# A change to a kernel

A Trainium2 kernel in Tile for eight cores. Each change is traced through the code before it is run; then its result is given, and at the end why.

## The inputs

From the reference program:

~~~python
D_MODEL = 2048
BATCH = 1
SEQ = 512
DEPTH = 1
GRID_W = 64
CTX_LEN = 256
HG_HEADS = 8
HG_DK = 128
HG_DV = 128
HG_WIDTH = HG_HEADS * HG_DV
HG_CHUNK = 32
ATT_HEADS = 8
ATT_KV_HEADS = 2
HEAD_DIM = 128
ATT_WIDTH = ATT_HEADS * HEAD_DIM
WINDOW = 128
ATT_BLOCK = 128
ROPE_THETA = 10000.0
D_MIX = HG_WIDTH + ATT_WIDTH
HG_COLS = 3 * HG_HEADS * HG_DK + 2 * HG_HEADS * HG_DV
ATT_COLS = (ATT_HEADS + 2 * ATT_KV_HEADS) * HEAD_DIM
IN_COLS = HG_COLS + ATT_COLS
D_FF = ((8 * D_MODEL + 3 * 256 - 1) // (3 * 256)) * 256
N_MOD = 6
RMS_EPS = 1e-6
NEG_INF = -1e30
LB_SLACK = 1.0
kernel_name = "hymba_style_hgrn2_window_gqa_dit_block"
_drawn_inputs = setup_float32
def setup_float32(seed: int = 0) -> dict:
    key = jax.random.key(0)
    ks = jax.random.split(key, 17)
    nrm = lambda k, shape, s: s * jax.random.normal(k, shape, jnp.float32)
    hg_lb = nrm(ks[9], (DEPTH + 1, 2, HG_HEADS * HG_DK), 0.1).at[DEPTH].add(LB_SLACK)
    return {
        "x": nrm(ks[0], (BATCH, SEQ, D_MODEL), 1.0),
        "c": nrm(ks[1], (BATCH, D_MODEL), 1.0),
        "ctx": nrm(ks[2], (BATCH, CTX_LEN, D_MODEL), 1.0),
        "c_ctx": nrm(ks[3], (D_MODEL,), 1.0),
        "w_mod": nrm(ks[4], (DEPTH, D_MODEL, N_MOD * D_MODEL), 0.5 * D_MODEL ** -0.5),
        "b_mod": nrm(ks[5], (DEPTH, N_MOD * D_MODEL), 0.01),
        "norm_mix_g": 1.0 + nrm(ks[6], (DEPTH, D_MODEL), 0.05),
        "norm_ffn_g": 1.0 + nrm(ks[7], (DEPTH, D_MODEL), 0.05),
        "w_in": nrm(ks[8], (DEPTH, D_MODEL, IN_COLS), D_MODEL ** -0.5),
        "hg_lb": hg_lb,
        "hg_norm_g": 1.0 + nrm(ks[10], (DEPTH, HG_DV), 0.05),
        "q_norm_g": 1.0 + nrm(ks[11], (DEPTH, HEAD_DIM), 0.05),
        "k_norm_g": 1.0 + nrm(ks[12], (DEPTH, HEAD_DIM), 0.05),
        "attn_sink": nrm(ks[13], (DEPTH, ATT_HEADS), 1.0),
        "w_out": nrm(ks[14], (DEPTH, D_MIX, D_MODEL), D_MIX ** -0.5),
        "w_gate_up": nrm(ks[15], (DEPTH, D_MODEL, 2 * D_FF), D_MODEL ** -0.5),
        "w_down": nrm(ks[16], (DEPTH, D_FF, D_MODEL), D_FF ** -0.5),
    }
def setup_float32(seed=0):
    import zlib
    import numpy as np
    out = dict(_drawn_inputs(seed))
    spreads = {}
    factors = {'ctx': 4.188,
     'b_mod': 5.477,
     'norm_mix_g': 5.85,
     'norm_ffn_g': 3.647,
     'hg_norm_g': 6.611,
     'q_norm_g': 8.0,
     'k_norm_g': 8.0,
     'attn_sink': 8.0}
    for name, (base, spread) in spreads.items():
        noise = np.random.default_rng([zlib.crc32(name.encode()), seed]).standard_normal(out[name].shape)
        drawn = base * np.exp(spread * noise) if base else spread * noise
        out[name] = __import__('jax').numpy.asarray(drawn.astype(out[name].dtype))
    for name, factor in factors.items():
        out[name] = (out[name] * factor).astype(out[name].dtype)
    return out
def setup_inputs():
    return {k: jnp.asarray(v).astype(jnp.bfloat16) for k, v in setup_float32(0).items()}
~~~

## The kernel

This version passes the check below. Parts that the changes do not touch are left out, as marked.

~~~python
import numpy as np
import concourse.bass as bass
from concourse import mybir
BF = mybir.dt.bfloat16
F32 = mybir.dt.float32
U8 = mybir.dt.uint8
ALU = mybir.AluOpType
ACTF = mybir.ActivationFunctionType
AX = mybir.AxisListType.X
ALL = [list(range(8))]
EPS = 1e-6
def input_shard_spec():
    a = ("core_a", "core_b", "hbm")
    return {
        "ctx": (None, a, None),
        "hg_lb": (None, None, a),
        "attn_sink": (None, a),
        "w_out": (None, None, a),
        "w_down": (None, None, a),
    }
def _rope_table():
    p = np.arange(128)
    inv = 10000.0 ** (-np.arange(32, dtype=np.float64) / 32)
    row = np.stack([2 * n + p // 64 for n in range(4)], 1)[:, :, None] * inv
    col = (p % 64)[:, None] * inv
    parts = [np.cos(row), np.sin(row), -np.sin(row)]
    cparts = [np.cos(col), np.sin(col), -np.sin(col)]
    t = np.concatenate([a.reshape(128, 128) for a in parts] + cparts, 1)
    return np.ascontiguousarray(t.astype(np.float32))
def _ropek_table():
    inv = 10000.0 ** (-np.arange(32, dtype=np.float64) / 32)
    out = np.zeros((8, 96, 2, 2, 2, 32))
    out[:, :, 0] = 1.0
    for r in range(8):
        for p in range(64):
            for b, pos in enumerate((r, p)):
                out[r, p, 0, b, :, :] = np.cos(pos * inv)
                out[r, p, 1, b, 0] = -np.sin(pos * inv)
                out[r, p, 1, b, 1] = np.sin(pos * inv)
    return np.ascontiguousarray(out.reshape(768, 256).astype(np.float32))
def _consts():
    i = np.arange(128)
    s, t = i[:, None], i[None, :]
    same = (s // 64) == (t // 64)
    mf = (same & (s <= t)).astype(np.uint8)
    mb = (same & (s >= t)).astype(np.uint8)
    m = np.concatenate([np.tile(mf, (1, 4)), np.tile(mb, (1, 4))], 1)
    ident = (s == t).astype(np.float32)
    left = np.where(t >= s, 0.0, -1e30)
    right = np.where(t <= s, 0.0, -1e30)
    c = np.concatenate([ident, left, right], 1).astype(np.float32)
    return np.ascontiguousarray(m), np.ascontiguousarray(c)
def kernel(tc, ins, outs):
# ... lines 54 to 67 left out
    wd_d = ins["w_down"][0]
    bmod = ins["b_mod"][0]
    from contextlib import ExitStack
    with ExitStack() as st:
        E = st.enter_context
        big = E(tc.tile_pool(name="big", bufs=1))
        sm = E(tc.tile_pool(name="sm", bufs=1))
        K = 1024
        def B(name, shape, dt, off, **kw):
            return big.tile(shape, dt, name=name, offset=int(off), **kw)
        def R2(name, shape, dt, off):
            return big.tile(shape, dt, name=name, tag="r_" + name, bufs=2, offset=int(off))
        def S2(name, shape, dt):
            return sm.tile(shape, dt, name=name, tag="s_" + name, bufs=2)
# ... lines 82 to 90 left out
        HB = 104 * K
# ... lines 92 to 99 left out
        CG = B("CG", [128, 4, 2, 2, 32], F32, HB + 37 * K)
        SG = B("SG", [128, 4, 2, 2, 32], F32, HB + 39 * K)
# ... lines 102 to 104 left out
        x1g_all = [B("x1ga0", [128, 8, 2, 258], BF, 153 * K), B("x1ga1", [128, 8, 2, 256], BF, 162 * K)]
# ... lines 106 to 109 left out
        wC = B("wC", [128, 16, 256], BF, 8 * K)
# ... lines 111 to 113 left out
        EN = mybir.EngineType
# ... lines 115 to 118 left out
        cc_in = sm.tile([128, 2, 16], BF, name="cc_in")
        nc.scalar.dma_start(cc_in[:, 0, :], ins["c"][0].rearrange("(p j) -> p j", p=128))
        nc.scalar.dma_start(cc_in[:, 1, :], ins["c_ctx"].rearrange("(p j) -> p j", p=128))
        identf = sm.tile([128, 128], F32, name="identf")
        nc.scalar.dma_start(identf[:], cst_d[:, 0:128])
        def wmload(chunk):
            t = big.tile([128, 16, 256], BF, name=f"wm{chunk}", tag="wm", bufs=3, offset=80 * K)
            nc.sync.dma_start(t[:], wmod[:, :, bass.ds(pid * 256 + chunk * 2048, 256)])
            return t
        def wload(g):
            o = pid * 128 + col_src[g]
            dst = Wf[:, g] if g < 2 else Wi[:] if g == 2 else Waq[:] if g == 3 else Wqg[:, g - 4]
            nc.sync.dma_start(dst, win[:, :, bass.ds(o, 128)])
        scr = sm.tile([1, 32], BF, name="scr")
        scr32 = sm.tile([1, 32], F32, name="scr32")
        ngate = [0]
        def gate(ap):
            k_ = ngate[0]
            ngate[0] += 1
            dst = scr if ap.dtype == BF else scr32
            nc.sync.dma_start(dst[0:1, k_:k_ + 1], ap)
# ... lines 140 to 142 left out
        rows = sm.tile([32, 128], BF, name="rows")
# ... lines 144 to 150 left out
        ident = sm.tile([128, 128], BF, name="ident")
        nc.vector.tensor_copy(ident[:], identf[:])
        ones_r = sm.tile([128, 1], BF, name="ones_r")
        nc.vector.memset(ones_r[:], 1.0)
        one_row = sm.tile([1, 128], BF, name="one_row")
        nc.vector.memset(one_row[:], 1.0)
        mhalf = sm.tile([128, 1], F32, name="mhalf")
        nc.vector.memset(mhalf[:], -0.5)
        modall = sm.tile([128, 8, 2, 2, 2], F32, name="modall")
        mymod = sm.tile([128, 2, 2, 2], F32, name="mymod")
        shf_all = sm.tile([128, 8, 2], BF, name="shf_all")
        shf_my = sm.tile([128, 2], BF, name="shf_my")
        ssq_all = [sm.tile([128, 8, 2], F32, name=f"ssqa{h}") for h in range(2)]
        ps1 = E(tc.tile_pool(name="ps1", bufs=1, space=bass.MemoryType.PSUM))
        PB = 2048
        def mm(shape=[128, 512], name="mm"):
            return ps1.tile(shape, F32, name=name, tag="mm", bufs=2, offset=2 * PB)
        def tr(shape, name="tr", dt=BF):
            return ps1.tile(shape, dt, name=name, tag="tr", bufs=2, offset=0)
# ... lines 170 to 174 left out
        S = cc1.sems
        nsem = [0]
        def ag(dst, src, pat, cc=None, sems=None, a2a=False):
            if cc is None:
                sem = S[nsem[0]]
                nsem[0] += 1
                cc = cc1
            else:
                sem = sems.pop(0)
            cc.remote_dma_broadcast_einops(dst, src, remote_sem=sem, **{"rearrange" if a2a else "repeat": pat})
            cc.wait_inc(sem, 16, acquire=[dst])
        def POW(ap, p=128, f=1):
            nc.gpsimd.tensor_tensor(ap, ap, mhalf[0:p, :].broadcast_to((p, f)), op=ALU.pow)
        junk = B("junk", [96, 2048], BF, 36 * K)
        ssx = sm.tile([96, 1], F32, name="ssx")
        nc.scalar.activation(junk[:], xs[:], ACTF.Square, accum_out=ssx[:])
        rx = sm.tile([96, 1], F32, name="rx")
        nc.vector.tensor_scalar(rx[:], ssx[:], 1.0 / 2048, EPS, op0=ALU.mult, op1=ALU.add)
        POW(rx[:], 96)
        sct = sm.tile([128, 2, 16], F32, name="sct")
        nc.scalar.activation(sct[:], cc_in[:], ACTF.Tanh, scale=0.5)
        scc = sm.tile([128, 2, 16], BF, name="scc")
# ... lines 197 to 213 left out
        cols = sm.tile([128, 32], F32, name="cols")
# ... lines 215 to 228 left out
        AB = sm.tile([128, 2, 2], F32, name="AB")
        lbt = sm.tile([128, 4], F32, name="lbt")
# ... lines 231 to 234 left out
        hng = sm.tile([128, 1], F32, name="hng")
# ... lines 236 to 238 left out
        rope = sm.tile([128, 480], F32, name="rope")
        nc.sync.dma_start(rope[:], rope_d[:, :])
        kt = sm.tile([96, 2, 2, 2, 32], F32, name="kt")
        nc.sync.dma_start(kt[:].rearrange("p a b w f -> p (a b w f)"), ropek_d[bass.ds(pid * 96, 96), :])
        gb = sm.tile([128, 2, 128], BF, name="gb")
# ... lines 244 to 249 left out
        msk = sm.tile([128, 2, 512], U8, name="msk")
        nc.sync.dma_start(msk[:], msk_d[:, :].rearrange("p (a b) -> p a b", a=2))
        mbf = sm.tile([128, 2, 128], F32, name="mbf")
        nc.sync.dma_start(mbf[:], cst_d[:, 128:384].rearrange("p (a b) -> p a b", a=2))
        sink = sm.tile([128, 1], BF, name="sink")
        nc.sync.dma_start(sink[:], ins["attn_sink"][0:1, 0:1].broadcast_to((128, 1)))
        wload(4)
        GUC = pid * 704
        def guload(dst, col, n):
            nc.sync.dma_start(dst, wgu_d[:, :, bass.ds(GUC + col, n)])
        nc.gpsimd.memset(scm[:], 0.0)
# ... lines 261 to 269 left out
        gbf = sm.tile([128, 128], F32, name="gbf")
# ... lines 271 to 284 left out
        def modul(dst, src, j, lc, on_act):
            R, h = j // 2, j % 2
            o_ = dst[:, j, :].rearrange("p (r t) -> p r t", r=8)
            if on_act:
                nc.scalar.activation(o_, src[:, :, j, :], ACTF.Identity, scale=modall[:, R, h, 0, lc:lc + 1], bias=modall[:, R, h, 1, lc:lc + 1])
            else:
                nc.vector.tensor_scalar(o_, src[:, :, j, :], modall[:, R, h, 0, lc:lc + 1], modall[:, R, h, 1, lc:lc + 1], op0=ALU.mult, op1=ALU.add)
        with tc.manual_schedule(engines={EN.Activation}):
# ... lines 293 to 297 left out
            for d in range(2):
# ... lines 299 to 303 left out
                for j in range(16):
                    nc.tensor.matmul(fl[:], Wf[:, d, j, :], hTl[:, j, :], start=(j == 0), stop=(j == 15))
                nc.scalar.activation(tt[:, d, 256:768] if d == 0 else tt[:, d, 0:512], fl[:], ACTF.Tanh, scale=0.5)
            for d in range(2):
                nc.scalar.activation(lf[:, d, :], tt[:, d, :], ACTF.Ln, scale=AB[:, 0, d:d + 1], bias=AB[:, 1, d:d + 1])
            for d in range(2):
                nc.vector.tensor_tensor_scan(pc[:, d, 1:769], lf[:, d, :], lf[:, d, :], 0.0, op0=ALU.add, op1=ALU.bypass)
        def rope_mul(src, cg, sg_, n, p):
            ra = R2("ra", [128, 2, 2, 2, 32], F32, 68 * K)
            rb = R2("rb", [128, 2, 2, 2, 32], F32, 70 * K)
            pv = src.rearrange("p q (b w f) -> p q b w f", b=2, w=2)
            nc.vector.tensor_tensor(ra[0:p], pv, cg, op=ALU.mult)
            for w in range(2):
                nc.vector.tensor_tensor(rb[0:p, :, :, w, :], pv[:, :, :, 1 - w, :], sg_[:, :, :, w, :], op=ALU.mult)
            return ra, rb
        pkv = mm([96, 4, 128], name="pkv")
        for j in range(16):
            nc.tensor.matmul(pkv[:].rearrange("p a b -> p (a b)"), hown[:, j, :], Wkv[j // 8][:, j % 8, :], start=(j == 0), stop=(j == 15))
        ssk = sm.tile([96, 2], F32, name="ssk")
# ... lines 323 to 327 left out
        for d in range(2):
            nc.gpsimd.tensor_scalar(tt[:, d, :], tt[:, d, :], -1.0, AB[:, 0, d:d + 1], op0=ALU.add, op1=ALU.mult)
        nsink = sm.tile([128, 2], F32, name="nsink")
        nc.gpsimd.tensor_scalar(nsink[:, 0:1], sink[:], -1.0, None, op0=ALU.mult)
        nc.gpsimd.tensor_copy(nsink[:, 1:2], sink[:])
        mbias = sm.tile([128, 2, 128], BF, name="mbias")
        nc.gpsimd.tensor_copy(mbias[:], mbf[:])
        kvb = B("kvb", [96, 4, 128], BF, HB + 32 * K)
        nc.scalar.copy(kvb[:, 2:4, :], pkv[:, 2:4, :])
        rak, rbk = rope_mul(pkv[:, 0:2, :], kt[:, None, 0].broadcast_to((96, 2, 2, 2, 32)), kt[:, None, 1].broadcast_to((96, 2, 2, 2, 32)), 2, 96)
        qrk = R2("qr", [128, 2, 128], F32, 72 * K)
# ... lines 339 to 342 left out
        for q in range(4):
            nc.tensor.transpose(pkt[:, q, :], kvb[:, q, :], ident[0:96, 0:96])
        kvs = B("kvs", [128, 8, 2, 96], BF, 75 * K)
        pkt_v = pkt[:].rearrange("p (w h) t -> p h w t", h=2)
# ... lines 347 to 349 left out
        wload(5)
        gate(kvs[0:1, 0, 0, 0:1])
        wm_gm = wmload(2)
        wm_sf = wmload(4)
        xown = sm.tile([128, 4, 256], BF, name="xown")
        nc.sync.dma_start(xown[:], x[:, bass.ds(pid * 256, 256)].rearrange("(n p) c -> p n c", p=128))
        brow = sm.tile([1, 256], BF, name="brow")
        nc.sync.dma_start(brow[:], bmod[bass.ds(pid * 256 + 5 * 2048, 256)][None, :])
        lnh = sm.tile([128, 1], F32, name="lnh")
        nc.gpsimd.memset(lnh[:], float(np.log(0.5)))
        vi = B("vi", [128, 6, 128], BF, 56 * K)
        vv = B("vv", [128, 6, 128], BF, 57.5 * K)
        pic = mm([128, 2, 128], name="pic")
        for i in range(2):
            for j in range(16):
                nc.tensor.matmul(pic[:, i, :], hTc[:, j, i * 128:(i + 1) * 128], Wi[:, j, :], start=(j == 0), stop=(j == 15))
        nc.scalar.copy(vi[:, 0:2, :], pic[:])
        pil = mm([128, 4, 128], name="pil")
        for i in range(4):
            for j in range(16):
                nc.tensor.matmul(pil[:, i, :], hTl[:, j, i * 128:(i + 1) * 128], Wi[:, j, :], start=(j == 0), stop=(j == 15))
        nc.scalar.copy(vi[:, 2:6, :], pil[:])
        for d in range(2):
            M = pc[:, d, 32:32 + 768].rearrange("p (c t) -> p c t", t=64)[:, :, 0:1]
            src = pc[:, d, 1:769] if d == 0 else pc[:, d, 0:768]
            nc.vector.tensor_tensor(lf[:, d, :].rearrange("p (c t) -> p c t", t=64), src.rearrange("p (c t) -> p c t", t=64),
                                    M.broadcast_to((128, 12, 64)), op=ALU.subtract)
            sgn = 1.0 if d == 0 else -1.0
            nc.scalar.activation(ek[:, d, :], lf[:, d, :], ACTF.Exp, scale=-sgn)
            nc.vector.scalar_tensor_tensor(kinv[:, d, :], tt[:, d, :], -1.0, ek[:, d, :], op0=ALU.mult, op1=ALU.mult)
        dd = sm.tile([128, 2, 11], F32, name="dd")
# ... lines 381 to 384 left out
        def pb(b, shape, name, dt=F32):
            return ps1.tile(shape, dt, name=name, tag=f"k{b}", bufs=1, offset=b * PB)
        def pb2(b, shape, name):
            return ps1.tile(shape, F32, name=name, tag=f"kk{b}", bufs=1, offset=b * PB)
        wo = B("wo", [128, 16, 256], BF, 48 * K)
        nc.sync.dma_start(wo[:], wo_d)
        rqk = sm.tile([128, 4], F32, name="rqk")
        nrq = sm.tile([128, 4], F32, name="nrq")
        qTs = B("qTs", [128, 4, 128], BF, 59 * K)
        pls = {}
        def aq_mm(i2, i, bank, js=range(16)):
            if i == 0 and js[0] == 0:
                pls[i2] = pb(bank, [128, 2, 128], "pl")
            for j in js:
                nc.tensor.matmul(pls[i2][:, i, :], hTl[:, j, (2 * i2 + i) * 128:(2 * i2 + i + 1) * 128], Waq[:, j, :], start=(j == 0), stop=(j == 15))
        def aq_stat(i2):
            for i in range(2):
                sqj = S2("sqj", [128, 128], BF)
                nc.scalar.activation(sqj[:], pls[i2][:, i, :], ACTF.Square, accum_out=rqk[:, 2 * i2 + i:2 * i2 + i + 1])
        def aq_rstd(i2):
            sl = slice(2 * i2, 2 * i2 + 2)
            nc.gpsimd.tensor_scalar(rqk[:, sl], rqk[:, sl], 128 * EPS, None, op0=ALU.add)
            POW(rqk[:, sl], 128, 2)
            nc.gpsimd.tensor_scalar(nrq[:, sl], rqk[:, sl], -1.0, None, op0=ALU.mult)
        qkbs = {}
        def aq_rope(i2):
            sl = slice(2 * i2, 2 * i2 + 2)
            ra, rb = rope_mul(pls[i2][:], CG[:, sl], SG[:, sl], 2, 128)
            qkb = R2("qkb", [128, 2, 128], BF, 74.5 * K)
            nc.vector.tensor_tensor(qkb[:].rearrange("p q d -> p (q d)"), ra[:].rearrange("p q b w f -> p (q b w f)"), rb[:].rearrange("p q b w f -> p (q b w f)"), op=ALU.add)
            qkbs[i2] = qkb
        def aq_T(i2):
            sl = slice(2 * i2, 2 * i2 + 2)
            pk = pb(0, [128, 2, 128], "pk2", BF)
            for i in range(2):
                nc.tensor.transpose(pk[:, i, :], qkbs[i2][:, i, :], ident[:])
            nc.vector.tensor_copy(qTs[:, sl, :], pk[:])
        def v_tiles():
            vTc = B("vTc", [128, 768], BF, 60 * K)
            nc.gpsimd.tensor_copy(vTc[:, 0:256].rearrange("p (r t) -> p r t", r=8), kv_all[:, :, 1, 64:96])
            nc.gpsimd.tensor_copy(vTc[:, 256:768].rearrange("p (r t) -> p r t", r=8), kv_all[:, :, 1, 0:64])
            return vTc
        def v_T(vTc):
            pk = pb(0, [128, 6, 128], "pkv6", BF)
            for b in range(6):
                nc.tensor.transpose(pk[:, b, :], vTc[:, b * 128:(b + 1) * 128], ident[:])
            return pk
        vblk = [[0, 1, 2, 3, 4, 5], [2, 3, 4, 5, 0, 1]]
        Wst = [[B(f"Ws{d}{b}", [128, 128], F32, 62 * K + (2 * d + b) * 512) for b in range(2)] for d in range(2)]
        Rb = [B(f"Rb{d}", [128, 8, 128], BF, (64 + 2 * d) * K) for d in range(2)]
        order = [list(range(12)), list(range(11, -1, -1))]
        def kin_T(d):
            pk = pb(d, [128, 6, 128], "pkT", BF)
            for b in range(6):
                nc.tensor.transpose(pk[:, b, :], kinv[:, d, b * 128:(b + 1) * 128], ident[:])
            nc.vector.tensor_copy(kiT[:, d, :, :], pk[:])
        pus = {}
        def u_mm(grp, bank):
            pu2 = pus[grp] = [pb(bank + h_, [128, 2, 2, 128], "pu") for h_ in range(2)]
            for d in range(2):
                for u in range(4):
                    c = order[d][grp * 4 + u]
                    blk, half = c // 2, c % 2
                    nc.tensor.matmul(pu2[half][:, d, u // 2, :], kiT[half * 64:half * 64 + 64, d, blk, :], vi[half * 64:half * 64 + 64, vblk[d][blk], :], start=True, stop=True)
        def u_steps(grp, us=range(4)):
            for u in us:
                for d in range(2):
                    u_step(grp, d, u, pus[grp])
        def u_step(grp, d, u, pu2):
# ... lines 454 to 457 left out
            if sidx == 0:
                nc.vector.tensor_copy(cur[:], pu_u)
                return
            dc = dd[:, d, c - 1:c] if d == 0 else dd[:, d, c:c + 1]
            if sidx >= 4:
                lc = c - 4 if d == 0 else c
                if d == 0 or grp == 2:
                    nc.scalar.activation(Rb[d][:, lc, :], prev[:], ACTF.Copy, scale=dc)
                else:
                    nc.gpsimd.tensor_scalar(Rb[d][:, lc, :], prev[:], dc, None, op0=ALU.mult)
            if sidx < 11:
                nc.vector.scalar_tensor_tensor(cur[:], prev[:], dc, pu_u, op0=ALU.mult, op1=ALU.add)
        def q_mm(hf, bank):
            ts = slice(hf * 256, hf * 256 + 256)
            pq = pb(bank, [128, 256], "pq")
            for j in range(16):
                nc.tensor.matmul(pq[:], Wqg[:, 0, j, :], hTl[:, j, ts], start=(j == 0), stop=(j == 15))
            return pq
        def q_tanh(hf, pq):
            ts = slice(hf * 256, hf * 256 + 256)
            nc.scalar.activation(qsb[:, ts], pq[:], ACTF.Tanh, scale=0.5)
        def q_post(hf, pq):
            ts = slice(hf * 256, hf * 256 + 256)
            nc.vector.scalar_tensor_tensor(qsb[:, ts], qsb[:, ts], 1.0, pq[:], op0=ALU.add, op1=ALU.mult)
            nc.gpsimd.tensor_tensor(qdec[:, 1, ts], qsb[:, ts], eq[:, 1, ts], op=ALU.mult)
            nc.vector.tensor_tensor(qdec[:, 0, ts], qsb[:, ts], eq[:, 0, ts], op=ALU.mult)
        thg = B("thg", [128, 512], F32, HB + 6 * K)
        sg = sm.tile([128, 512], BF, name="sg")
        def g_mm(hf, bank):
            ts = slice(hf * 256, hf * 256 + 256)
            pgt = pb(bank, [128, 256], "pgt")
            for j in range(16):
                nc.tensor.matmul(pgt[:], Wqg[:, 1, j, :], hTl[:, j, ts], start=(j == 0), stop=(j == 15))
            return pgt
        def g_tanh(hf, pgt):
            ts = slice(hf * 256, hf * 256 + 256)
            nc.scalar.activation(thg[:, ts], pgt[:], ACTF.Tanh, scale=0.5)
        def g_post(hf, pgt):
            ts = slice(hf * 256, hf * 256 + 256)
            nc.vector.scalar_tensor_tensor(sg[:, ts], thg[:, ts], 1.0, pgt[:], op0=ALU.add, op1=ALU.mult)
        def intra(hf, bank):
            ts = slice(hf * 256, hf * 256 + 256)
            psc = pb(bank, [128, 2, 256], "psc")
            for d in range(2):
                for i in range(2):
                    o = qoff[d] + (2 * hf + i) * 128
                    nc.tensor.matmul(psc[:, d, i * 128:(i + 1) * 128], kinv[:, d, o:o + 128], qdec[:, d, (2 * hf + i) * 128:(2 * hf + i + 1) * 128], start=True, stop=True)
            nc.vector.copy_predicated(scm[:, :, ts], msk[:, :, ts], psc[:])
        def out_T(hf, bank):
            poT = pb(bank, [128, 256], "poT")
            for i in range(2):
                for d in range(2):
                    nc.tensor.matmul(poT[:, i * 128:(i + 1) * 128], vi[:, 2 + 2 * hf + i, :], scm[:, d, (2 * hf + i) * 128:(2 * hf + i + 1) * 128], start=(d == 0 and i == 0), stop=False, skip_group_check=True)
            for u in range(4):
                for d in range(2):
                    lc = 4 * hf + u
                    nc.tensor.matmul(poT[:, u * 64:(u + 1) * 64], Rb[d][:, lc, :], qdec[:, d, lc * 64:(lc + 1) * 64], start=False, stop=True, skip_group_check=True)
            return poT
        o1 = B("o1", [128, 512], F32, HB + 2 * K)
        ohT = [sm.tile([128, 256], BF, name=f"ohT{h}") for h in range(2)]
        oaT = [sm.tile([128, 256], BF, name=f"oaT{h}") for h in range(2)]
        rTs = [sm.tile([128, 2], F32, name=f"rT{h}") for h in range(2)]
        def ro_sq(hf, poT):
            osq = B(f"osq{hf}", [128, 256], BF, HB + 4 * K + hf * 512)
            nc.scalar.activation(osq[:], poT[:], ACTF.Square)
            return osq
        def ro_ss(hf, osq, bank):
            pss = pb(bank, [128, 2], "pss")
            for i in range(2):
                nc.tensor.matmul(pss[:, i:i + 1], osq[:, i * 128:(i + 1) * 128], ones_r[:], start=True, stop=True)
            nc.vector.tensor_scalar(rTs[hf][:], pss[:], 1.0 / 128, EPS, op0=ALU.mult, op1=ALU.add)
            POW(rTs[hf][:], 128, 2)
        def ro_o1(hf, poT):
            ts = slice(hf * 256, hf * 256 + 256)
            nc.vector.scalar_tensor_tensor(o1[:, ts], poT[:], hng[:], sg[:, ts], op0=ALU.mult, op1=ALU.mult)
        def spread(dst, src, i):
            nc.tensor.matmul(dst, src[:, i:i + 1].broadcast_to((128, 128)), identf[:], start=True, stop=True)
        def ro_half(hf, bank):
            rso = pb(bank, [128, 256], "rso")
            for i in range(2):
                spread(rso[:, i * 128:(i + 1) * 128], rTs[hf], i)
            ts = slice(hf * 256, hf * 256 + 256)
            nc.vector.tensor_tensor(ohT[hf][:], o1[:, ts], rso[:], op=ALU.mult)
        Pn = {}
        def attn_front(n, bank):
            kb = [b for b in (n - 1, n, n + 1) if 0 <= b < 4]
            nb = len(kb)
            ps_ = pb2(bank, [128, 1024], "ps_")
            nc.tensor.matmul(ps_[:, 256:512].rearrange("p (r t) -> p r t", r=8), qTs[:, n, :], kv_all[:, :, 0, 64:96], start=True, stop=True)
            nc.tensor.matmul(ps_[:, 512:512 + nb * 128].rearrange("p (r t) -> p r t", t=64), qTs[:, n, :], kv_all[:, 2 * kb[0]:2 * kb[-1] + 2, 0, 0:64], start=True, stop=False, skip_group_check=True)
            if n > 0:
                nc.tensor.matmul(ps_[:, 512:640], ident[:], mbias[:, 0, :], start=False, stop=(n == 3), skip_group_check=True)
            if n < 3:
                nc.tensor.matmul(ps_[:, 512 + (nb - 1) * 128:512 + nb * 128], ident[:], mbias[:, 1, :], start=False, stop=True, skip_group_check=True)
            nt = 2 + nb
            sc = ps_[:, 256:256 + nt * 128]
            mx = sm.tile([128, 2], F32, name=f"mx{n}")
            nc.vector.reduce_max(mx[:, 0:1], sc, axis=AX)
            nc.vector.tensor_scalar(mx[:, 1:2], mx[:, 0:1], nrq[:, n:n + 1], nsink[:, 0:1], op0=ALU.mult, op1=ALU.min)
            P = big.tile([128, 640], BF, name="P", tag="r_P", bufs=4, offset=75 * K)
            sme = sm.tile([128, 4], F32, name=f"sme{n}")
            nc.scalar.activation(P[:, 0:nt * 128], sc, ACTF.Exp, scale=rqk[:, n:n + 1], bias=mx[:, 1:2], accum_out=sme[:, 0:1])
            nc.scalar.activation(sme[:, 1:2], nsink[:, 1:2], ACTF.Exp, bias=mx[:, 1:2])
            Pn[n] = (P, sme)
        def attn_norm(n):
            P, sme = Pn[n]
            nt = 2 + len([b for b in (n - 1, n, n + 1) if 0 <= b < 4])
            nc.vector.tensor_tensor(sme[:, 2:3], sme[:, 0:1], sme[:, 1:2], op=ALU.add)
            nc.vector.reciprocal(sme[:, 3:4], sme[:, 2:3])
            nc.vector.tensor_scalar(P[:, 0:nt * 128], P[:, 0:nt * 128], sme[:, 3:4], None, op0=ALU.mult)
            Pn[n] = P
        def attn_back(n):
            kb = [b for b in (n - 1, n, n + 1) if 0 <= b < 4]
            nt = 2 + len(kb)
            P = Pn[n]
            pp = pb(2 if n == 1 else 0, [128, 5, 128], "pp", BF)
            for b in range(nt):
                nc.tensor.transpose(pp[:, b, :], P[:, b * 128:(b + 1) * 128], ident[:])
            PT = R2("PT", [128, 5, 128], BF, 72 * K)
            if n != 2:
                nc.vector.tensor_copy(PT[:, 0:nt, :], pp[:, 0:nt, :])
            else:
                nc.scalar.copy(PT[:, 0:nt, :], pp[:, 0:nt, :])
            Pn[n] = PT
        def attn_pv(n):
            kb = [b for b in (n - 1, n, n + 1) if 0 <= b < 4]
            nt = 2 + len(kb)
            PT = Pn[n]
            po = pb(7 if n < 2 else 1, [128, 128], "po")
            for b in range(nt):
                vb = b if b < 2 else 2 + kb[b - 2]
                nc.tensor.matmul(po[:], vv[:, vb, :], PT[:, b, :], start=(b == 0), stop=(b == nt - 1))
            dst = oaT[n // 2][:, (n % 2) * 128:(n % 2) * 128 + 128]
            if n % 2:
                nc.scalar.copy(dst, po[:])
            else:
                nc.vector.tensor_copy(dst, po[:])
        x1b = sm.tile([128, 2, 2, 256], BF, name="x1b")
        rsb = []
        def out_part(hf, px1, part):
            src = (mg_h, mg_a)[part][hf]
            for h in range(2):
                for k_ in range(8):
                    nc.tensor.matmul(px1[:, h, :], wo[:, part * 8 + k_, h * 128:(h + 1) * 128], src[:, k_, :],
                                     start=(part == 0 and h == 0 and k_ == 0), stop=(part == 1 and k_ == 7), skip_group_check=True)
        def x1_post(hf, px1):
            ts = slice(hf * 256, hf * 256 + 256)
            x1T = R2("x1T", [128, 2, 256], F32, HB + 8 * K)
            x1s = R2("x1s", [128, 2, 256], BF, HB + 12 * K)
            x1q = R2("x1q", [128, 2, 256], BF, HB + 14 * K)
            for h in range(2):
                nc.vector.scalar_tensor_tensor(x1T[:, h, :], px1[:, h, :], gtm[:, h:h + 1], xTo[:, h, ts], op0=ALU.mult, op1=ALU.add)
                nc.scalar.activation(x1s[:, h, :], x1T[:, h, :], ACTF.Copy, scale=Gf[:, h:h + 1])
            ag(x1g_all[hf][:, :, :, 0:256], x1s[:], "R p h t -> S p R h t")
            nc.scalar.activation(x1q[:], x1T[:], ACTF.Square)
            return x1T, x1q
        def x1_ssq(hf, x1T, x1q):
            pq_ = pb(0, [128, 2], "pq_")
            for i in range(2):
                for h in range(2):
                    nc.tensor.matmul(pq_[:, i:i + 1], x1q[:, h, i * 128:(i + 1) * 128], ones_r[:], start=(h == 0), stop=(h == 1))
            ssq_s = R2("ssq_s", [128, 2], F32, HB + 16 * K)
            nc.vector.tensor_copy(ssq_s[:], pq_[:])
            ssq_[hf] = ssq_s
            ag(ssq_all[hf][:], ssq_s[:], "R p t -> S p R t")
        r1s = {}
        ssq_ = {}
        def rstd_a(hf):
            r1 = sm.tile([128, 2], F32, name=f"r1{hf}")
            nc.gpsimd.tensor_tensor(ssq_all[hf][:, 0:4], ssq_all[hf][:, 0:4], ssq_all[hf][:, 4:8], op=ALU.add)
            nc.gpsimd.tensor_tensor(ssq_all[hf][:, 0:2], ssq_all[hf][:, 0:2], ssq_all[hf][:, 2:4], op=ALU.add)
            nc.gpsimd.tensor_tensor(r1[:], ssq_all[hf][:, 0], ssq_all[hf][:, 1], op=ALU.add)
            nc.gpsimd.tensor_scalar(r1[:], r1[:], 1.0 / 2048, EPS, op0=ALU.mult, op1=ALU.add)
            POW(r1[:], 128, 2)
            r1s[hf] = r1
        def x1_bf(hf, x1T):
            nc.gpsimd.tensor_copy(x1b[:, hf], x1T[:])
        def rstd(hf):
            r1 = r1s[hf]
            pr = pb(1, [128, 256], "pr")
            for i in range(2):
                spread(pr[:, i * 128:(i + 1) * 128], r1, i)
            r_ = B(f"rsb{hf}", [128, 256], F32, (74 + hf) * K)
            nc.scalar.copy(r_[:], pr[:])
            rsb.append(r_)
        x1tok = B("x1tok", [128, 4, 256], BF, 72 * K)
        def x1_tok(n):
            px = pb(n % 2, [128, 2, 128], "px2", BF)
            for h in range(2):
                nc.tensor.transpose(px[:, h, :], x1b[:, n // 2, h, (n % 2) * 128:(n % 2) * 128 + 128], ident[:])
            nc.vector.tensor_copy(x1tok[:, n, :], px[:].rearrange("p a b -> p (a b)"))
        act_all = [B(f"act{h}", [128, 8, 6, 256], BF, (104 + 24 * h) * K) for h in range(2)]
        y_all = [B(f"y{n}", [128, 8, 256], BF, (56 + 4 * n) * K) for n in range(4)]
        act_my = [B(f"actm{h}", [128, 6, 256], BF, (170 + 3 * h) * K) for h in range(2)]
        bias = sm.tile([128, 11], F32, name="bias")
        ffb = [5, 4, 2, 3]
        ffn_ = [0]
        def fft(shape, name):
            n_ = ffn_[0]
            ffn_[0] += 1
            return pb(ffb[n_] if n_ < 4 else (7, 5, 4, 2, 3, 6)[(n_ - 4) % 6], shape, name)
        def wcol(kt, t):
            if t == 5:
                return wM[:, kt, :]
            if t in (4, 10):
                return wE[:, kt, t // 10, 0:128]
            w_, o_ = ((wA, wC)[t // 2], (t % 2) * 128) if t < 4 else ((wB, wD)[(t - 6) // 2], (t % 2) * 128)
            return w_[:, kt, o_:o_ + 128]
        def gate_mm(hf, tt_):
            xa = x1g_all[hf]
            n = 257 if hf == 0 else 256
            dst = fft([128, n], f"pg{tt_ % 2}")
            for kt in range(16):
                nc.tensor.matmul(dst[:], wcol(kt, tt_), xa[:, kt // 2, kt % 2, 0:n], start=(kt == 0), stop=(kt == 15))
            if hf == 0:
                nc.vector.tensor_copy(bias[:, tt_:tt_ + 1], dst[:, 256:257])
            return dst[:, 0:256]
        def gate_up(hf, t, mid=None, pre=None):
            if pre:
                pg, pu_ = pre
            else:
                pg = gate_mm(hf, t)
                pu_ = gate_mm(hf, t + 6) if t < 5 else None
            if mid:
                mid()
            gu_b(hf, t, *gu_a(hf, t, pg, pu_))
        def gu_a(hf, t, pg, pu_):
            g1 = R2("g1", [128, 256], F32, 176 * K)
            gs = R2("gs", [128, 256], BF, 180 * K)
            nc.vector.tensor_tensor(g1[:], pg, rsb[hf][:], op=ALU.mult)
            if t < 5:
                u1 = R2("u1", [128, 256], F32, 178 * K)
                nc.scalar.activation(gs[:], g1[:], ACTF.Silu, bias=bias[:, t:t + 1])
                nc.vector.tensor_tensor(u1[:], pu_, rsb[hf][:], op=ALU.mult)
                return gs, u1
            u2 = R2("u2", [64, 256], BF, 181 * K)
            nc.scalar.activation(gs[0:64, :], g1[0:64, :], ACTF.Silu, bias=bias[0:64, 5:6])
            nc.scalar.activation(u2[:], g1[64:128, :], ACTF.Identity, bias=bias[64:128, 5:6])
            return gs, u2
        def gu_b(hf, t, gs, u1):
            if t < 5:
                nc.vector.scalar_tensor_tensor(act_my[hf][:, t, :], u1[:], bias[:, t + 6:t + 7], gs[:], op0=ALU.add, op1=ALU.mult)
            else:
                nc.vector.tensor_tensor(act_my[hf][0:64, 5, :], gs[0:64, :], u1[:], op=ALU.mult)
        def down(n, cc, T, wd):
            hf, o = n // 2, (n % 2) * 128
            py = fft([128, 256], "py")
            first = True
            for t in range(6):
                for r in range(8):
                    kp = 128 if t < 5 else 64
                    nc.tensor.matmul(py[:], act_all[hf][0:kp, r, t, o:o + 128], wd[0:kp, r, t, :], start=first, stop=(t == 5 and r == 7))
                    first = False
            y1 = R2("y1", [128, 256], F32, 182 * K)
            nc.vector.tensor_tensor(y1[:], py[:], gtf[:], op=ALU.mult)
            yb = R2("yb", [128, 256], BF, 184 * K)
            nc.vector.tensor_tensor(yb[:], y1[:], x1tok[:, n, :], op=ALU.add)
            ag(y_all[n][:], yb[:], "R p c -> S p R c", cc, T)
            nc.sync.dma_start(out[0, n * 128:(n + 1) * 128, :].rearrange("p (r c) -> p r c", r=8), y_all[n][:])
        kin_T(0)
        kin_T(1)
        for d in range(2):
            nc.scalar.activation(eq[:, d, :], lf[:, d, qoff[d]:qoff[d] + 512], ACTF.Exp, scale=(1.0, -1.0)[d], bias=lnh[:])
        vTc = v_tiles()
        aq_mm(0, 0, 2)
        u_mm(0, 6)
        u_mm(1, 4)
        aq_mm(0, 1, 2)
        u_steps(0)
        aq_stat(0)
        pq0 = q_mm(0, 3)
        u_steps(1, (0, 1))
        q_tanh(0, pq0)
        u_steps(1, (2, 3))
        u_mm(2, 6)
        q_post(0, pq0)
        pgt0 = g_mm(0, 1)
        u_steps(2)
        intra(0, 5)
        aq_rstd(0)
        pkv6 = v_T(vTc)
        aq_mm(1, 0, 3)
        poT0 = out_T(0, 4)
        osq = ro_sq(0, poT0)
        g_tanh(0, pgt0)
        nc.scalar.copy(vv[:], pkv6[:])
        aq_rope(0)
        aq_mm(1, 1, 3, range(8))
        ro_ss(0, osq, 2)
        g_post(0, pgt0)
        aq_T(0)
        ro_o1(0, poT0)
        aq_mm(1, 1, 3, range(8, 16))
        aq_stat(1)
        ro_half(0, 2)
        ag(mg_h[0][:], ohT[0][:], "R p t -> S p R t")
        gate(ohT[0][0:1, 0:1])
        wm_hf = wmload(3)
        attn_front(0, 6)
        attn_front(1, 4)
        pxo = [pb(2 * h, [128, 4, 128], "px", BF) for h in range(2)]
        for h in range(2):
            for n in range(4):
                nc.tensor.transpose(pxo[h][:, n, :], xown[:, n, h * 128:(h + 1) * 128], ident[:])
        pq1 = q_mm(1, 1)
        attn_norm(0)
        xTo = sm.tile([128, 2, 512], BF, name="xTo")
        for h in range(2):
            nc.vector.tensor_copy(xTo[:, h, :], pxo[h][:].rearrange("p a b -> p (a b)"))
        attn_norm(1)
        q_tanh(1, pq1)
        px = pb(6, [128, 2, 256], "px10")
        pm2 = pb(5, [128, 3, 2], "pm2")
        def mod2(kind):
            wmt = (wm_gm, wm_sf, wm_hf)[kind]
            for h in range(2):
                for j in range(16):
                    nc.tensor.matmul(pm2[:, kind, h:h + 1], wmt[:, j, h * 128:(h + 1) * 128], scc[:, 0, j:j + 1], start=(j == 0), stop=(j == 15))
        attn_back(0)
        mod2(0)
        attn_back(1)
        attn_pv(0)
        mod2(1)
        attn_pv(1)
        ag(mg_a[0][:], oaT[0][:], "R p t -> S p R t")
        gate(oaT[0][0:1, 128:129])
        guload(wA[:], 0, 256)
        q_post(1, pq1)
        aq_rstd(1)
        aq_rope(1)
        out_part(0, px, 0)
        mod2(2)
        gtm = sm.tile([128, 2], F32, name="gtm")
        Gf = sm.tile([128, 2], F32, name="Gf")
        nc.vector.tensor_tensor(gtm[:], pm2[:, 0, :], bcol(2), op=ALU.add)
        nc.vector.tensor_tensor(Gf[:], pm2[:, 1, :], bcol(4), op=ALU.add)
        nc.vector.scalar_tensor_tensor(Gf[:], Gf[:], 1.0, cols[:, 14:16], op0=ALU.add, op1=ALU.mult)
        nc.vector.tensor_tensor(shf_my[:], pm2[:, 2, :], bcol(3), op=ALU.add)
        ag(shf_all[:], shf_my[:], "R p f -> S p R f")
        out_part(0, px, 1)
        x1a, x1q0 = x1_post(0, px)
        intra(1, 4)
        aq_T(1)
        pgt1 = g_mm(1, 7)
        g_tanh(1, pgt1)
        poT1 = out_T(1, 1)
        osq = ro_sq(1, poT1)
        x1_ssq(0, x1a, x1q0)
        gate(ssq_[0][0:1, 0:1])
        guload(wB[:], 5632, 256)
        attn_front(2, 2)
        g_post(1, pgt1)
        ro_ss(1, osq, 4)
        ro_o1(1, poT1)
        attn_front(3, 6)
        ro_half(1, 4)
        ag(mg_h[1][:], ohT[1][:], "R p t -> S p R t")
        gate(ohT[1][0:1, 0:1])
        guload(wC[:], 256, 256)
        nc.vector.tensor_copy(x1g_all[0][:, :, :, 256], shf_all[:])
        x1_bf(0, x1a)
        attn_norm(2)
        pg00 = gate_mm(0, 0)
        attn_back(2)
        attn_norm(3)
        pg01 = gate_mm(0, 1)
        attn_pv(2)
        attn_back(3)
        attn_pv(3)
        ag(mg_a[1][:], oaT[1][:], "R p t -> S p R t")
        gate(oaT[1][0:1, 128:129])
        guload(wD[:], 5632 + 256, 256)
        guload(wE[:, :, 0, :], 512, 192)
        guload(wE[:, :, 1, :], 5632 + 512, 192)
        rstd_a(0)
        pu00 = gate_mm(0, 6)
        pu01 = gate_mm(0, 7)
        rstd(0)
        px = pb(6, [128, 2, 256], "px11")
        out_part(1, px, 0)
        out_part(1, px, 1)
        for hf in range(2):
            nc.gpsimd.memset(act_my[hf][64:128, 5, :], 0.0)
        x1b_, x1q1 = x1_post(1, px)
        ga = gu_a(0, 0, pg00, pu00)
        gb_ = gu_a(0, 1, pg01, pu01)
        pg02 = gate_mm(0, 2)
        x1_ssq(1, x1b_, x1q1)
        gate(ssq_[1][0:1, 0:1])
        wm_gf = wmload(5)
        for w in range(2):
            nc.gpsimd.tensor_copy(wM[:, :, w * 64:w * 64 + 64], wE[:, :, w, 128:192])
        rstd_a(1)
        x1_bf(1, x1b_)
        gu_b(0, 0, *ga)
        gu_b(0, 1, *gb_)
        pu02 = gate_mm(0, 8)
        gate_up(0, 2, None, (pg02, pu02))
        cm1.__exit__(None, None, None)
        gtf = sm.tile([128, 256], F32, name="gtf")
        def gate_ffn():
            pgf = pb(1, [128, 256], "pgf")
            for j in range(16):
                nc.tensor.matmul(pgf[:], scc[:, 0, j:j + 1].broadcast_to((128, 128)), wm_gf[:, j, :], start=(j == 0), stop=False)
            nc.tensor.matmul(pgf[:], one_row[:], brow[:], start=False, stop=True)
            nc.scalar.copy(gtf[:], pgf[:])
        sh2 = [act_all[0][:], act_all[1][:]] + [y_all[n][:] for n in range(4)]
        with tc.collective(replica_groups=ALL, shared_outs=sh2, sems=8) as cc2:
            T = list(cc2.sems)
            for hf in range(2):
                for t in range(6):
                    if hf == 0 and t > 2:
                        gate_up(hf, t)
                    elif hf == 1:
                        gate_up(hf, t, (lambda: rstd(1)) if t == 0 else None)
                    if hf == 0 and t in (3, 4) or hf == 1 and t in (1, 2):
                        x1_tok(2 * hf + t - (3, 1)[hf])
                    if hf == 0 and t == 4:
                        gate_ffn()
                        wd = B("wd", [128, 8, 6, 256], BF, 80 * K)
                        for r in range(8):
                            nc.sync.dma_start(wd[:, r, 0:5, :], wd_d[704 * r:704 * r + 640, :].rearrange("(t p) c -> p t c", p=128))
                        nc.sync.dma_start(wd[0:64, :, 5, :], wd_d.rearrange("(r f) c -> f r c", f=704)[640:704])
                    if t in (2, 5):
                        p = t // 3
                        ag(act_all[hf][:, :, 3 * p:3 * p + 3, :], act_my[hf][:, 3 * p:3 * p + 3, :], "R p t c -> S p R t c", cc2, T)
            for n in range(4):
                down(n, cc2, T, wd)
~~~

## The check

Each version is built for the chip and then run in the instruction-level simulator with its race detector on. The run must end, and the outputs must be finite and agree with the reference within bounds. A version can fail by a data race, a semaphore race, a deadlock, NaN or inf, wrong values, a read of memory that it has not written, or a refusal by the build. The simulator fills memory that was never written with NaN and refuses most reads of bytes that still belong to an earlier tile. Tile gives a tile its slot at its first write; tiles of one tag take their slots in the order in which the code first writes them, while other ready work may be reordered; a deadlock over slots is found when the kernel is built. The race detector takes semaphore waits and drains, with what follows from them, as order. Queue order serves between TensorE's matmuls and transposes, except in the row-tile case below; on another engine it does not order a compute instruction's write after an earlier compute instruction's read, whatever the distance. It also counts as data races, when nothing orders them, two engines on one PSUM bank and 32-partition quadrant, reads included; two matmuls from different row tiles of one tiling mode into one bank and quadrant; and two Pool instructions in which different Q7 cores both read or both write the same 16 partitions, the cores being counted from each operand's start partition. A wait on an engine's compute instruction covers its earlier compute instructions. Most reads of SBUF or PSUM bytes last written under another tensor's name are refused, padding included.

## Change 1, to the kernel above

~~~diff
--- before.py
+++ after.py
@@ -413,9 +413,9 @@
             qkb = R2("qkb", [128, 2, 128], BF, 74.5 * K)
             nc.vector.tensor_tensor(qkb[:].rearrange("p q d -> p (q d)"), ra[:].rearrange("p q b w f -> p (q b w f)"), rb[:].rearrange("p q b w f -> p (q b w f)"), op=ALU.add)
             qkbs[i2] = qkb
-        def aq_T(i2):
+        def aq_T(i2, bank):
             sl = slice(2 * i2, 2 * i2 + 2)
-            pk = pb(0, [128, 2, 128], "pk2", BF)
+            pk = pb(bank, [128, 2, 128], "pk2", BF)
             for i in range(2):
                 nc.tensor.transpose(pk[:, i, :], qkbs[i2][:, i, :], ident[:])
             nc.vector.tensor_copy(qTs[:, sl, :], pk[:])
@@ -650,12 +650,12 @@
         y_all = [B(f"y{n}", [128, 8, 256], BF, (56 + 4 * n) * K) for n in range(4)]
         act_my = [B(f"actm{h}", [128, 6, 256], BF, (170 + 3 * h) * K) for h in range(2)]
         bias = sm.tile([128, 11], F32, name="bias")
-        ffb = [5, 4, 2, 3]
+        ffb = [6, 7, 5, 4]
         ffn_ = [0]
         def fft(shape, name):
             n_ = ffn_[0]
             ffn_[0] += 1
-            return pb(ffb[n_] if n_ < 4 else (7, 5, 4, 2, 3, 6)[(n_ - 4) % 6], shape, name)
+            return pb(ffb[n_] if n_ < 4 else (3, 6, 5, 7, 4, 2)[(n_ - 4) % 6], shape, name)
         def wcol(kt, t):
             if t == 5:
                 return wM[:, kt, :]
@@ -699,14 +699,17 @@
                 nc.vector.scalar_tensor_tensor(act_my[hf][:, t, :], u1[:], bias[:, t + 6:t + 7], gs[:], op0=ALU.add, op1=ALU.mult)
             else:
                 nc.vector.tensor_tensor(act_my[hf][0:64, 5, :], gs[0:64, :], u1[:], op=ALU.mult)
+                nc.scalar.copy(act_my[hf][64:128, 5, :], act_my[hf][0:64, 5, :])
+        def pack(hf):
+            v = act_all[hf][64:128, :, 5, :].rearrange("p (a b) c -> p a b c", b=2)
+            nc.vector.tensor_copy(v[:, :, 0, :], v[:, :, 1, :])
         def down(n, cc, T, wd):
             hf, o = n // 2, (n % 2) * 128
             py = fft([128, 256], "py")
             first = True
             for t in range(6):
-                for r in range(8):
-                    kp = 128 if t < 5 else 64
-                    nc.tensor.matmul(py[:], act_all[hf][0:kp, r, t, o:o + 128], wd[0:kp, r, t, :], start=first, stop=(t == 5 and r == 7))
+                for r in (range(8) if t < 5 else range(0, 8, 2)):
+                    nc.tensor.matmul(py[:], act_all[hf][:, r, t, o:o + 128], wd[:, r, t, :], start=first, stop=(t == 5 and r == 6))
                     first = False
             y1 = R2("y1", [128, 256], F32, 182 * K)
             nc.vector.tensor_tensor(y1[:], py[:], gtf[:], op=ALU.mult)
@@ -744,48 +747,46 @@
         aq_rope(0)
         aq_mm(1, 1, 3, range(8))
         ro_ss(0, osq, 2)
+        aq_T(0, 5)
         g_post(0, pgt0)
-        aq_T(0)
-        ro_o1(0, poT0)
         aq_mm(1, 1, 3, range(8, 16))
         aq_stat(1)
+        ro_o1(0, poT0)
+        attn_front(0, 6)
         ro_half(0, 2)
         ag(mg_h[0][:], ohT[0][:], "R p t -> S p R t")
         gate(ohT[0][0:1, 0:1])
         wm_hf = wmload(3)
-        attn_front(0, 6)
         attn_front(1, 4)
         pxo = [pb(2 * h, [128, 4, 128], "px", BF) for h in range(2)]
         for h in range(2):
             for n in range(4):
                 nc.tensor.transpose(pxo[h][:, n, :], xown[:, n, h * 128:(h + 1) * 128], ident[:])
-        pq1 = q_mm(1, 1)
-        attn_norm(0)
-        xTo = sm.tile([128, 2, 512], BF, name="xTo")
-        for h in range(2):
-            nc.vector.tensor_copy(xTo[:, h, :], pxo[h][:].rearrange("p a b -> p (a b)"))
-        attn_norm(1)
-        q_tanh(1, pq1)
         px = pb(6, [128, 2, 256], "px10")
-        pm2 = pb(5, [128, 3, 2], "pm2")
+        pm2 = pb(1, [128, 3, 2], "pm2")
         def mod2(kind):
             wmt = (wm_gm, wm_sf, wm_hf)[kind]
             for h in range(2):
                 for j in range(16):
                     nc.tensor.matmul(pm2[:, kind, h:h + 1], wmt[:, j, h * 128:(h + 1) * 128], scc[:, 0, j:j + 1], start=(j == 0), stop=(j == 15))
+        mod2(0)
+        mod2(1)
+        attn_norm(0)
         attn_back(0)
-        mod2(0)
+        attn_norm(1)
+        xTo = sm.tile([128, 2, 512], BF, name="xTo")
+        for h in range(2):
+            nc.vector.tensor_copy(xTo[:, h, :], pxo[h][:].rearrange("p a b -> p (a b)"))
         attn_back(1)
         attn_pv(0)
-        mod2(1)
         attn_pv(1)
         ag(mg_a[0][:], oaT[0][:], "R p t -> S p R t")
         gate(oaT[0][0:1, 128:129])
         guload(wA[:], 0, 256)
-        q_post(1, pq1)
         aq_rstd(1)
         aq_rope(1)
         out_part(0, px, 0)
+        aq_T(1, 0)
         mod2(2)
         gtm = sm.tile([128, 2], F32, name="gtm")
         Gf = sm.tile([128, 2], F32, name="Gf")
@@ -796,48 +797,47 @@
         ag(shf_all[:], shf_my[:], "R p f -> S p R f")
         out_part(0, px, 1)
         x1a, x1q0 = x1_post(0, px)
-        intra(1, 4)
-        aq_T(1)
-        pgt1 = g_mm(1, 7)
-        g_tanh(1, pgt1)
-        poT1 = out_T(1, 1)
-        osq = ro_sq(1, poT1)
+        pq1 = q_mm(1, 3)
         x1_ssq(0, x1a, x1q0)
         gate(ssq_[0][0:1, 0:1])
         guload(wB[:], 5632, 256)
+        guload(wC[:], 256, 256)
+        q_tanh(1, pq1)
+        q_post(1, pq1)
+        pgt1 = g_mm(1, 7)
+        g_tanh(1, pgt1)
         attn_front(2, 2)
+        intra(1, 4)
+        nc.vector.tensor_copy(x1g_all[0][:, :, :, 256], shf_all[:])
         g_post(1, pgt1)
+        pg00 = gate_mm(0, 0)
+        poT1 = out_T(1, 5)
+        osq = ro_sq(1, poT1)
+        attn_norm(2)
+        attn_front(3, 2)
+        pg01 = gate_mm(0, 1)
         ro_ss(1, osq, 4)
         ro_o1(1, poT1)
-        attn_front(3, 6)
+        attn_back(2)
+        attn_norm(3)
+        pu00 = gate_mm(0, 6)
         ro_half(1, 4)
         ag(mg_h[1][:], ohT[1][:], "R p t -> S p R t")
-        gate(ohT[1][0:1, 0:1])
-        guload(wC[:], 256, 256)
-        nc.vector.tensor_copy(x1g_all[0][:, :, :, 256], shf_all[:])
-        x1_bf(0, x1a)
-        attn_norm(2)
-        pg00 = gate_mm(0, 0)
-        attn_back(2)
-        attn_norm(3)
-        pg01 = gate_mm(0, 1)
         attn_pv(2)
         attn_back(3)
+        x1_bf(0, x1a)
+        rstd_a(0)
+        pu01 = gate_mm(0, 7)
         attn_pv(3)
         ag(mg_a[1][:], oaT[1][:], "R p t -> S p R t")
         gate(oaT[1][0:1, 128:129])
         guload(wD[:], 5632 + 256, 256)
         guload(wE[:, :, 0, :], 512, 192)
         guload(wE[:, :, 1, :], 5632 + 512, 192)
-        rstd_a(0)
-        pu00 = gate_mm(0, 6)
-        pu01 = gate_mm(0, 7)
         rstd(0)
-        px = pb(6, [128, 2, 256], "px11")
+        px = pb(2, [128, 2, 256], "px11")
         out_part(1, px, 0)
         out_part(1, px, 1)
-        for hf in range(2):
-            nc.gpsimd.memset(act_my[hf][64:128, 5, :], 0.0)
         x1b_, x1q1 = x1_post(1, px)
         ga = gu_a(0, 0, pg00, pu00)
         gb_ = gu_a(0, 1, pg01, pu01)
@@ -856,7 +856,7 @@
         cm1.__exit__(None, None, None)
         gtf = sm.tile([128, 256], F32, name="gtf")
         def gate_ffn():
-            pgf = pb(1, [128, 256], "pgf")
+            pgf = pb(0, [128, 256], "pgf")
             for j in range(16):
                 nc.tensor.matmul(pgf[:], scc[:, 0, j:j + 1].broadcast_to((128, 128)), wm_gf[:, j, :], start=(j == 0), stop=False)
             nc.tensor.matmul(pgf[:], one_row[:], brow[:], start=False, stop=True)
@@ -872,14 +872,19 @@
                         gate_up(hf, t, (lambda: rstd(1)) if t == 0 else None)
                     if hf == 0 and t in (3, 4) or hf == 1 and t in (1, 2):
                         x1_tok(2 * hf + t - (3, 1)[hf])
-                    if hf == 0 and t == 4:
+                    if hf == 1 and t == 0:
                         gate_ffn()
                         wd = B("wd", [128, 8, 6, 256], BF, 80 * K)
                         for r in range(8):
                             nc.sync.dma_start(wd[:, r, 0:5, :], wd_d[704 * r:704 * r + 640, :].rearrange("(t p) c -> p t c", p=128))
-                        nc.sync.dma_start(wd[0:64, :, 5, :], wd_d.rearrange("(r f) c -> f r c", f=704)[640:704])
+                        for h in range(2):
+                            wv = wd[h * 64:h * 64 + 64, :, 5, :].rearrange("p (a b) c -> p a b c", b=2)
+                            nc.sync.dma_start(wv[:, :, 0, :], wd_d.rearrange("(r h f) c -> h f r c", h=2, f=704)[h, 640:704])
                     if t in (2, 5):
                         p = t // 3
                         ag(act_all[hf][:, :, 3 * p:3 * p + 3, :], act_my[hf][:, 3 * p:3 * p + 3, :], "R p t c -> S p R t c", cc2, T)
+            pack(0)
             for n in range(4):
                 down(n, cc2, T, wd)
+                if n == 0:
+                    pack(1)
~~~

### Trace

1. The diff, in order.
   - `aq_T` takes a bank: `aq_T(0, 5)`, `aq_T(1, 0)`.
   - `ffb` becomes 6,7,5,4, and the later cycle 3,6,5,7,4,2.
   - `gu_b` at t=5 adds a ScalarE copy into `act_my[hf][64:128, 5, :]`; new `pack` moves odd r into even r in `act_all`; `down` runs r=0,2,4,6 at t=5 on 128 rows.
   - First half: `aq_T(0)`, `ro_o1`, `attn_front(0)` move; `pm2` goes to bank 1; `mod2` comes early; the `xTo` copies now follow `attn_back(0)`.
   - Second half: `q_mm(1)` to bank 3 after `x1_post(0)`; `wC` load earlier and one gate gone; `out_T(1)` to 5, `attn_front(3)` to 2, `px11` to 2; the memsets go.
   - Tail: `pgf` to bank 0; `gate_ffn` and `wd` load at hf 1, t 0; upper half of `wd` loaded; `pack` calls.

2. PSUM, first half. `aq_T(0, 5)` follows `intra(0, 5)`, whose `psc` is read by `copy_predicated` earlier in the code. `attn_front(0, 6)` spans banks 6 and 7, last held by group 2's `pu`, consumed in `u_steps(2)`. `attn_front(1, 4)` spans 4 and 5: `poT0` (4) was read last in `ro_o1(0, poT0)`, and `pk2` (5) in the copy into `qTs`, both earlier. Both fronts read `qTs[:, 0]` and `[:, 1]`, written by `aq_T(0, 5)`, and `rqk`/`nrq` from `aq_rstd(0)`. `pm2` in bank 1 follows `pgt0`, read last in `g_post(0, pgt0)`. It lives until `gtm`, `Gf` and `shf_my`; meanwhile bank use is 0, 2, 7, 3 and 6, never 1. Its six columns are complete groups one after another; the Trainium skill's page on PSUM says a starting matmul clears bits, not data, so finished columns survive.

3. Does `attn_back(0)` block on `pxo[0]`? Both use tag k0, `bufs=1`. `pp` is first written by PE transposes, and `pxo[0]` is still to be read by `nc.vector.tensor_copy(xTo[:, h, :], ...)`, which now comes later. On Vector the code order is `attn_norm(0)`, the `PT` copy, `attn_norm(1)`, the `xTo` copies. Held to that order it would be a cycle: `PT` copy needs `pp`, `pp` needs `pxo[0]` freed, freeing needs `xTo`. Tile may emit other ready work first, however. The `xTo` copy needs only the eight `xown` transposes and a fresh `xTo` tile; it takes nothing from `pp` or `PT`. So the `PT` copy is not ready, the `xTo` copy is, and its completion frees bank 0. The dependency graph has no cycle. `attn_back(1)` uses bank 2 after both copies in the code. The suspicion closes on `xTo` having no input from `attn_back(0)`.

4. PSUM, second half, bank by bank.
   - Bank 3: `pls[1]`, last read in `aq_rope(1)`; then `pq1`, last read in `q_post(1, pq1)`; then the upper half of `attn_front(2, 2)`, then of `attn_front(3, 2)`; then `pg02` (fft index 4).
   - Bank 2: `pp` of n=1, the two fronts, `px11`, read in `x1_post(1, px)`; index 9 comes later.
   - Bank 7: `po` twice, `pgt1` until `g_post(1, pgt1)`, then `pg01`, which is coded after it.
   - Bank 6: `px10` until `x1_post(0)`, then `pg00`.
   - Bank 5: `poT1` until `ro_o1(1, poT1)`, then `pu00`.
   - Bank 4: `psc`, `pss`, `rso`, then `pu01` after `ro_half(1, 4)`.
   - Bank 0: `pk2` of half 1, `pq_`, `pp` of n=2, `pp` of n=3, `pq_`. Bank 1: `pm2`, `po` twice, `pr`.
   No bank holds two live tiles.

5. The cycle 3,6,5,7,4,2. Index 5 (`pu02`) is bank 6, after `ga` read `pg00`. Indices 6 and 7 are 5 and 7, after `pu00` and `pg01` were read. Indices 8, 9, 10: 4, 2, 3. Half 1 starts at 11 in bank 6, then 5, 7, 4; each old tile is read by an earlier `gu_a`. `pgf` in bank 0 stands between `x1_tok(0)` and `x1_tok(2)`; `rstd(1)` uses bank 1.

6. Order of operands in half 1. `pg00` reads 257 columns; column 256 is written by `tensor_copy(x1g_all[0][:, :, :, 256], shf_all[:])`, which stands before it. `pu00`, `pu01` read `wB`, loaded earlier. `poT1` needs `scm` from `intra(1, 4)` and `qdec` from `q_post(1, pq1)`; both stand earlier. `attn_front(2)` and `(3)` follow `aq_T(1, 0)`.

7. Can the earlier `wC` load hit live weights? `wC` lies at 8K to 16K; the tiles it replaces are in left-out lines. If they include `Wqg`, `g_mm(1, 7)` is a later reader in the code. The DMA then waits for the release, which depends on all accessors; `g_mm(1, 7)` needs nothing queued behind that DMA. The same argument serves `wB`. The lost gate only paced the queue; `scr` columns are counted by `ngate`, with fewer now.

8. SBUF overlays with fixed offsets. `qkb` slot 1 is 75K to 75.5K, inside `P` slot 0 (75K to 76.25K). `aq_rope(1)` writes it after `attn_back(0)` read `P[0]`. `PT` slot 1 (73.25K to 74.5K) is read by `attn_pv(3)` before `rstd(0)` writes `rsb0` at 74K. `q_post(1)` now follows `x1_post(0)`; should `eq` (offset left out) lie under `x1T`, the write waits, and `q_post(1)` depends only on `pq1`, `qsb` and `eq`, not on `x1T`.

9. The removed memset: who writes rows 64 to 127 of `act_my` chunk 5? `nc.scalar.copy(act_my[hf][64:128, 5, :], act_my[hf][0:64, 5, :])` does, after the Vector multiply and before the `ag` at t=5. Start partitions are 0 and 64, 64 rows, as legal as the existing `u2` move from 64 to 0. The first `ag` sends chunks 0 to 2 only, all written.

10. `pack(0)`. `v` has shape [64, 4, 2, 256]; r=0,2,4,6 upper rows receive r=1,3,5,7 upper rows, which hold the copy of the odd core's rows 0 to 63. Read and write are disjoint, so the skill's warning about overlapping operands in two-port modes does not apply. Arrival is ordered by `cc.wait_inc(sem, 16, acquire=[dst])` over chunks 3 to 5; no later remote write targets these bytes. `pack(1)` stands after `down(0)`, which reads `act_all[0]` only, and before `down(2)`.

11. `wd`. For h=0, row index is 1408·a + f; for h=1, 1408·a + 704 + f, f in 640..703: cores 2a and 2a+1. Shapes [64, 4, 256] agree. At t=5, r=0: lower rows core 0, upper rows core 1; last r=6: cores 6 and 7. `stop` falls at t=5, r=6. Odd r of chunk 5 stays unwritten, but no matmul reads it. `wd` at 80K to 104K replaces the `wm` slots; `gate_ffn` reads `wm_gf` just before. `gtf` is ready before `down`.

12. Weighing. Nothing traced leads to a failure. The riskiest new access is `pp` of `attn_back(0)` in bank 0 ahead of the `xTo` copies; it closes because those copies read only `pxo`, so they can be emitted first. Second is the in-place `pack`, closed by the `acquire=[dst]` wait. The remaining doubt is offsets in left-out lines. The forecast is a pass.

Verdict before the run: it passes the check (chance of passing: 80 in 100).

### Result

The version deadlocked.

~~~text
concourse.bass_interp.DeadlockException: Deadlock detected!
Tile pp_1033 (needed by I-1034, InstMatmult from kernel.py::575) is waiting for a slot of tag 'k0' of pool 'ps1' (bufs=1); all of that tag's slots are held by px_954.
If the tiles on a line above must be live at the same time, raise bufs= for their tag or give some of them another tag.
If tiles on the same bytes must be live at the same time, give one of them other bytes, for example with offset= or a larger ring window.
Core 0, ins I-1035, InstMatmult from kernel.py::575 deadlocked waiting for instruction I-1034, InstMatmult from kernel.py::575 to start in instruction I-1035
Core 0, ins I-1036, InstMatmult from kernel.py::575 deadlocked waiting for instruction I-1035, InstMatmult from kernel.py::575 to start in instruction I-1036
Core 0, ins I-1039, InstTensorCopy from kernel.py::578 deadlocked waiting for instruction I-1035, InstMatmult from kernel.py::575 to complete in instruction I-1039
Core 0, ins I-1039, InstTensorCopy from kernel.py::578 deadlocked waiting for instruction I-1037, InstMatmult from kernel.py::575 to complete in instruction I-1039
Core 0, ins I-1039, InstTensorCopy from kernel.py::578 deadlocked waiting for instruction I-1036, InstMatmult 
~~~

## Trying a fix

The message names pp_1033, first written by I-1034 at line 575, waiting for tag 'k0', whose one slot px_954 holds. Only attn_back(0) fits: its transposes want bank 0 while pxo[0] is unread. I-1039 at line 578, the PT copy, waits for those transposes. The change moved the xTo copies, the only readers of pxo[0], behind that PT copy on Vector. Step 3 wrote down this cycle but let the xTo copies overtake; the build did not, likely because a left-out manual schedule holds Vector to code order. The message is cut after I-1039, so the xTo copy is not shown in it. The repair can put pxo[0]'s last read ahead of attn_back(0). Moving only the xTo copies keeps the early mod2 calls and every bank; it also keeps pxo[1]'s read ahead of attn_back(1).

~~~diff
--- before.py
+++ after.py
@@ -773,9 +773,9 @@
         mod2(1)
         attn_norm(0)
-        attn_back(0)
-        attn_norm(1)
         xTo = sm.tile([128, 2, 512], BF, name="xTo")
         for h in range(2):
             nc.vector.tensor_copy(xTo[:, h, :], pxo[h][:].rearrange("p a b -> p (a b)"))
+        attn_back(0)
+        attn_norm(1)
         attn_back(1)
         attn_pv(0)
~~~

Both pxo tiles are now read before attn_back(0) and attn_back(1) take banks 0 and 2, so code order alone frees the slots. Every later printed bank reuse also follows its last read in code order. No space is added. The remaining risk is a second cycle that the first hid: q_post(1) now follows x1_post(0), and if the left-out eq lies under x1T, Vector would wait on itself. Chance of passing: 77 in 100.

The patched version passed the check.

The run confirms that reading `pxo[0]` before `attn_back(0)` cures the fault; nothing was run on a chip. It does not confirm the manual schedule in left-out lines, which the try guessed at. Of the change, it gives up only the late place of the `xTo` copies. By the printed code, bank 5 for `attn_back(0)` would be another mend, which was not run: its last reader, the `Exp` of `attn_front(1, 4)`, stands earlier. "The only readers of pxo[0]" is loose in number: only the h=0 copy reads it.

## Why change 1 failed

The rule that decides is `pb`'s `bufs=1`: a tag with one slot takes no new tile until the old tile's last reader has finished, and the order deadlocks if that reader is held behind something that needs the new tile. Here the h=0 `xTo` copy stood behind the `PT` copy on Vector, and the build did not put it first; no printed line says why. Before the change both `xTo` copies stood ahead of `attn_back(0)`, so code order alone freed the bank.

On a chip. The build stops while the instructions are being ordered, so no program exists and nothing reaches a chip.

The trace in hindsight. Step 3 wrote out the exact ring and then dismissed it: "The dependency graph has no cycle", because the `xTo` copy "needs only the eight `xown` transposes" and could be emitted first. The stated rule is only that other ready work may be reordered, a permission and not a promise. Nothing printed gives the `xTo` copy precedence over the `PT` copy placed before it.

Step 12 repeats the error, naming this place the riskiest and closing it with the same argument. The bank indices of steps 4 and 5 hold. The patched version passed with the later bank order as the change left it, so no second fault was hidden behind the first. The worry about `eq` under `x1T`, raised in step 8 and again in the forecast of the try, did not come true.

To carry over. When a change moves a tile's last reader below the first write of the next tile in the same `bufs=1` tag, list the engine order between that reader and the new tile's own consumers. If the reader stands behind a consumer on one engine, and that engine is held to code order, as by a manual schedule, expect a deadlock.
